# Two-layer trunk: bidirectional SSD mixer, short convolution and gated FFN

A Trainium2 kernel in Tile, and a series of changes to it. Each change is traced through the code, then its result is given.

Each of the two layers runs `mixer` and then `ffn` on a transposed activation of 1024 features by 256 tokens, held in four `h` tiles. Weights stream through `issue`, which splits each chunk into a high and a low F32R part, and `products` sums three matmuls per block in a PSUM tile of `ps_mm` or, for the down projection of `ffn`, of `ps_g`. In `mixer`, twelve `SILUS` pairs fill `feat`; twelve `TRIPLES` and sixteen output steps follow, and the sixteen heads, their products and the group norms are spread over these steps by slot numbers through `later`, `run` and `heads`. Tile orders writers and readers of each tile and gives out slots per tag. `te.put` additionally chains every TensorE instruction in code order, and `table` and `lut` order activation-table loads against their users.

## The inputs

The reference program's inputs, by name, type and shape:

~~~text
x: float32 [1, 256, 1024]
w_in: float32 [2, 1024, 6176]
conv_xbc_w: float32 [2, 3, 2048]
conv_xbc_b: float32 [2, 2048]
dt_bias_f: float32 [2, 16]
dt_bias_b: float32 [2, 16]
a_log_f: float32 [2, 16]
a_log_b: float32 [2, 16]
d_skip: float32 [2, 16]
ssd_norm_w: float32 [2, 1024]
sc_conv_w: float32 [2, 3, 1024]
w_out: float32 [2, 2048, 1024]
norm1_w: float32 [2, 1024]
norm2_w: float32 [2, 1024]
w_ffn_up: float32 [2, 1024, 5632]
ffn_conv_w: float32 [2, 3, 5632]
ffn_conv_b: float32 [2, 5632]
w_ffn_down: float32 [2, 2816, 1024]
final_norm_w: float32 [1024]
~~~

## The kernel

This version passes the check below.

~~~python
import itertools
from contextlib import ExitStack
import numpy as np
import concourse.bass as bass
import concourse.tile as tile
from concourse import mybir
from concourse._compat import with_exitstack
F32 = mybir.dt.float32
F32R = mybir.dt.float32r
AF = mybir.ActivationFunctionType
ALU = mybir.AluOpType
PSUM = bass.MemoryType.PSUM
P = 128
L = 256
D = 1024
DEPTH = 2
HEADS = 16
GROUPS = 4
HPG = HEADS // GROUPS
D_FF = 2816
NFF = D_FF // P
EPS = 1e-5
KD = D // P
KC = 4
_PARTS = [("n1", 8), ("cw", 48), ("cb", 16), ("dsk", 8), ("gn", 8), ("sw", 24), ("n2", 8),
          ("fw", 132), ("fb", 44), ("fin", 8)]
COL, NPAR = {}, 0
for _n, _c in _PARTS:
    COL[_n] = NPAR
    NPAR += _c
TRIPLES = [(t, i) for i in range(4) for t in ("c", "v", "b")]
SILUS = [("B", 0), ("z", 0), ("B", 1), ("z", 1), ("C", 0), ("z", 2), ("C", 1), ("z", 3)] + [("x", i) for i in range(4)]
IN_ORDER = SILUS + TRIPLES
IN_BASE = {"z": 0, "x": 1024, "B": 2048, "C": 2560, "b": 3104, "c": 4128, "v": 5152}
DT_BASE = 3072
_STARTS = (1, 3, 3, 7, 9, 11, 11, 15, 17, 19, 19, 21, 21, 23, 24, 24)
HEADS_AT = {_n: _STARTS.count(_n) for _n in _STARTS}
HEAD_LAG = 4
NORM_LAG = 4
ROWS_AHEAD = 2
STAGES_AT = (3, 5, 7, 9)
SPLIT_FROM = 7
NORMS = {"n1": D, "n2": D, "fin": D, "gn": 2 * P}
NU = 4
LNEXP, SILU = "natural_log_exp_and_others", "silu_and_others"
AHEAD = 4
WARM = 12
LAG = 6
TAIL = 4
@with_exitstack
def hybrid_trunk(ctx: ExitStack, tc: tile.TileContext, xT, w_in, w_dt, w_out, w_up, w_dn, w_dnt,
                 par, hpar, ident_d, masks_d, out):
    nc = tc.nc
    const = ctx.enter_context(tc.tile_pool(name="const", bufs=1))
    wp = ctx.enter_context(tc.tile_pool(name="wp", bufs=4))
    act = ctx.enter_context(tc.tile_pool(name="act", bufs=28))
    kb = ctx.enter_context(tc.tile_pool(name="kb", bufs=10))
    kc2 = ctx.enter_context(tc.tile_pool(name="kc2", bufs=8))
    tmp = ctx.enter_context(tc.tile_pool(name="tmp", bufs=2))
    one = ctx.enter_context(tc.tile_pool(name="one", bufs=1))
    dram = ctx.enter_context(tc.tile_pool(name="dram", bufs=2, space=bass.MemoryType.DRAM))
    ps_mm = ctx.enter_context(tc.tile_pool(name="ps_mm", bufs=4, space=PSUM))
    ps_g = ctx.enter_context(tc.tile_pool(name="ps_g", bufs=4, space=PSUM))
    v, s = nc.vector, nc.scalar
    class te:
        last = None
        @classmethod
        def put(cls, i):
            if cls.last is not None:
                after(i, cls.last)
            cls.last = i
        @classmethod
        def matmul(cls, *args, **kw):
            cls.put(nc.tensor.matmul(*args, **kw))
        @classmethod
        def transpose(cls, *args):
            cls.put(nc.tensor.transpose(*args))
    def hilo(full, hi, lo):
        s.copy(hi, full)
        v.tensor_tensor(out=lo, in0=full, in1=hi.bitcast(F32), op=ALU.subtract)
    plan = []
    for l in range(DEPTH):
        ins = [(w_in[l, i, c], KC, 256) for i in range(len(IN_ORDER)) for c in range(2)]
        plan += ins[:1] + [(w_dt[l], KD, 32)] + ins[1:]
        plan += [(w_out[l, p, c], KC, 256) for p, c in OUT_ORDER]
        for kind, i in FFN_ORDER:
            plan += [(w_up[l, i, c], KC, 256) for c in range(2)] if kind == "up" else [(w_dn[l, i], 1, 1024)]
        plan += [(w_dnt[l, p], TAIL, 256) for p in range(4)]
    split = []
    pos = [0]
    tab = {"load": None, "uses": []}
    def after(a, b):
        tc.add_manual_dep(a.ins, b.ins.name,
                          mybir.DependencyInfo(mybir.DependencyClass.NoSync, mybir.DependencyReason.DATA),
                          reason="order on the engine")
    def table(name):
        load = s.preload_act_table_set(name)
        for i in tab["uses"] or [x for x in [tab["load"]] if x is not None]:
            after(load, i)
        tab["load"], tab["uses"] = load, []
    def lut(*args, **kw):
        i = s.activation(*args, **kw)
        after(i, tab["load"])
        tab["uses"].append(i)
    def issue(halves=1, between=lambda: None):
        src, kc, cols = plan[len(split)]
        n = kc * cols
        raw = wp.tile([P, KC * 256], F32, name="raw")
        wh = wp.tile([P, KC * 256], F32R, name="wh", bufs=7)
        if cols == 32:
            nc.sync.dma_start(out=raw[:, :n], in_=src)
            r3 = raw[:, :n].rearrange("p (k c) -> p k c", k=kc)
            w4 = wh[:, :2 * n].rearrange("p (k i c) -> p k i c", k=kc, i=2)
            hilo(r3, w4[:, :, 0, :], w4[:, :, 1, :])
            split.append((wh, None, kc, cols))
            return
        wl = wp.tile([P, KC * 256], F32R, name="wl", bufs=7)
        for i in range(halves):
            o = slice(i * n // halves, (i + 1) * n // halves)
            nc.sync.dma_start(out=raw[:, o], in_=src[:, o])
            hilo(raw[:, o], wh[:, o], wl[:, o])
            if i == 0:
                between()
        split.append((wh, wl, kc, cols))
    def chunk():
        while len(split) < min(len(plan), pos[0] + 1 + AHEAD):
            issue()
        got = split[pos[0]]
        split[pos[0]] = None
        pos[0] += 1
        return got
    def k1(name, dt=F32):
        t = kb.tile([P, L], dt, name=name, tag="k1")
        return t
    def k2(name, dt=F32):
        t = kc2.tile([P, 2, L], dt, name=name, tag="k2")
        return t
    def parts(name, dt=F32R):
        t = act.tile([P, 2, L], dt, name=name, tag="act")
        return t
    def bank(name):
        t = ps_g.tile([P, 2, L], F32, name=name, tag="g")
        return t
    table(LNEXP)
    h = [const.tile([P, 2, L], F32, name=f"h{p}") for p in range(4)]
    pars = [const.tile([P, NPAR], F32, name=f"pars{l}") for l in range(DEPTH)]
    wn = [const.tile([P, len(NORMS), 8], F32, name=f"wn{l}") for l in range(DEPTH)]
    ones = const.tile([P, P], F32, name="ones")
    v.memset(ones, 1.0)
    def load(p):
        nc.sync.dma_start(out=h[p], in_=xT[:, 2 * p:2 * p + 2, :])
    s.dma_start(out=pars[0][:, 0:8], in_=par[0, :, 0:8])
    load(0)
    issue(2, lambda: load(1))
    load(2)
    load(3)
    issue()
    issue(2)
    s.dma_start(out=pars[0][:, 8:], in_=par[0, :, 8:])
    warm = bank("warm")
    for _ in range(WARM):
        te.matmul(warm[:, 0, 0:P], ones, ones, start=True, stop=True)
    eps = const.tile([P, 1], F32, name="eps")
    v.memset(eps, EPS)
    hp = const.tile([64, 2 * DEPTH], F32, name="hp")
    nc.gpsimd.dma_start(out=hp, in_=hpar)
    ident = const.tile([P, P], F32, name="ident")
    masks = const.tile([P, 2, P], F32, name="masks")
    ea = const.tile([64, DEPTH], F32, name="ea")
    def constants():
        nc.gpsimd.dma_start(out=ident, in_=ident_d)
        nc.gpsimd.dma_start(out=masks, in_=masks_d)
        for l in range(1, DEPTH):
            nc.gpsimd.dma_start(out=pars[l], in_=par[l])
        lut(ea, hp[:, DEPTH:2 * DEPTH], AF.Exp)
    def scaled(l):
        for i, (name, n) in enumerate(NORMS.items()):
            a = s.activation(wn[l][:, i], pars[l][:, COL[name]:COL[name] + 8], AF.Identity, scale=-0.5 / n)
            if l:
                after(a, tab["uses"][-1])
    def wc(l, name, j):
        return wn[l][:, list(NORMS).index(name), j:j + 1]
    def pc(l, name, j):
        return pars[l][:, COL[name] + j:COL[name] + j + 1]
    def products(ps, wts, xs, first, last, js=None):
        wh, wl, kc, cols = wts
        for kk in range(kc):
            xh, xl = xs[kk]
            for j in js or range(cols // P):
                o = kk * cols + j * P
                a, b = wh[:, o:o + P], wl[:, o:o + P]
                f = first and kk == 0
                e = last and kk == kc - 1
                te.matmul(ps[:, j, :], a, xh, start=f and j == 0, stop=False, skip_group_check=True)
                te.matmul(ps[:, j, :], a, xl, start=False, stop=False, skip_group_check=True)
                te.matmul(ps[:, j, :], b, xh, start=False, stop=e, skip_group_check=True)
    def pair(xs, extra=None):
        ps = ps_mm.tile([P, 2, L], F32, name="mm")
        n = len(xs)
        for k in range(0, n, KC):
            products(ps, chunk(), xs[k:k + KC], k == 0, k + KC >= n)
            if extra is not None:
                extra(k)
        return ps
    def squares(p, src, acc):
        sq = k2("sq")
        s.activation(sq, src, AF.Square)
        if p == 0:
            return sq
        r = k2("sqa")
        v.tensor_tensor(out=r, in0=acc, in1=sq, op=ALU.add)
        return r
    def halves_sum(sq):
        r = k1("sqh")
        v.tensor_tensor(out=r, in0=sq[:, 0, :], in1=sq[:, 1, :], op=ALU.add)
        return r
    def rstd(sq, n, name, sq_on):
        tot = bank(name)[:, 0, :]
        te.matmul(tot, ones, sq, start=True, stop=True)
        r = tmp.tile([P, L], F32, name="rs1") if name == "tot" else k1("grs")
        return newton(tot, n, k1("ry"), k1("rt"), r, sq_on)
    def newton(tot, n, y, t, r, sq_on=s):
        lut(y, tot, AF.Ln, scale=1.0 / n, bias=eps)
        lut(y, y, AF.Exp, scale=-0.5)
        if sq_on is v:
            v.tensor_tensor(out=t, in0=y, in1=y, op=ALU.mult)
        else:
            s.activation(t, y, AF.Square)
        v.scalar_tensor_tensor(out=t, in0=tot, scalar=n * EPS, in1=t, op0=ALU.add, op1=ALU.mult)
        v.scalar_tensor_tensor(out=r, in0=t, scalar=-3.0 * n, in1=y, op0=ALU.add, op1=ALU.mult)
        return r
    def weighted(l, name):
        xs = []
        for p in range(4):
            hi, lo = parts("hwh"), parts("hwl")
            for j in range(2):
                w = pc(l, name, 2 * p + j)
                s.activation(hi[:, j, :], h[p][:, j, :], AF.Identity, scale=w)
                v.scalar_tensor_tensor(out=lo[:, j, :], in0=h[p][:, j, :], scalar=w,
                                       in1=hi[:, j, :].bitcast(F32), op0=ALU.mult, op1=ALU.subtract)
                xs.append((hi[:, j, :], lo[:, j, :]))
        return xs
    def normed(l, name, r):
        xs = []
        for p in range(4):
            hi, lo, n = parts("nh"), parts("nl"), k2("nf")
            for j in range(2):
                v.scalar_tensor_tensor(out=n[:, j, :], in0=h[p][:, j, :], scalar=wc(l, name, 2 * p + j),
                                       in1=r, op0=ALU.mult, op1=ALU.mult)
            hilo(n, hi, lo)
            xs += [(hi[:, j, :], lo[:, j, :]) for j in range(2)]
        return xs
    def both(r):
        return bass.AP(r.tensor, r.offset, [r.ap[0], [0, 2], r.ap[1]])
    class Norm:
        def __init__(self, l, name):
            self.l, self.name = l, name
            self.raw = weighted(l, name)
            self.sq = None
            for p in range(4):
                self.sq = squares(p, h[p], self.sq)
        def scale(self):
            if self.l == 0 and self.name == "n1":
                scaled(0)
            self.r = rstd(halves_sum(self.sq), D, "tot", v)
            self.full = normed(self.l, self.name, self.r)
        def whole(self):
            return pair(self.full)
        def take(self, ps, early):
            if not early:
                return [ps[:, 0, :], ps[:, 1, :]]
            u = k2("u")
            v.scalar_tensor_tensor(out=u, in0=ps, scalar=-0.5 / D, in1=both(self.r), op0=ALU.mult, op1=ALU.mult)
            return [u[:, 0, :], u[:, 1, :]]
        def pairs(self, extra=None):
            ps = [pair(self.raw, extra), pair(self.raw, lambda k: self.scale() if k == 0 else None)]
            for x in ps:
                yield self.take(x, True)
            for n in itertools.count(2):
                yield self.take(pair(self.raw if n < NU else self.full), n < NU)
    def conv(u, w0, w1, w2):
        acc = k1("cacc")
        s.activation(acc, u, AF.Identity, scale=w1)
        v.scalar_tensor_tensor(out=acc[:, 1:L], in0=u[:, 0:L - 1], scalar=w0, in1=acc[:, 1:L],
                               op0=ALU.mult, op1=ALU.add)
        v.scalar_tensor_tensor(out=acc[:, 0:L - 1], in0=u[:, 1:L], scalar=w2, in1=acc[:, 0:L - 1],
                               op0=ALU.mult, op1=ALU.add)
        return acc
    def taps(l, name, j, n):
        return [pc(l, name, i * n + j) for i in range(3)]
    def discretise(l, nm):
        ps = bank("dtp")
        wh = None
        def dots(k0):
            nonlocal wh
            if wh is None:
                wh = chunk()[0]
            for k in range(k0, k0 + KC):
                xh, xl = nm.raw[k]
                te.matmul(ps[0:64, 0, :], wh[:, k * 64:k * 64 + 64], xh, start=k == 0, stop=False, skip_group_check=True)
                te.matmul(ps[0:32, 0, :], wh[:, k * 64:k * 64 + 32], xl, start=False, stop=k == KD - 1,
                          skip_group_check=True)
        yield dots
        def row(name, dt=F32):
            return k1(name, dt)[0:64, 0:P]
        vv, q, z, z2, rl, a, cs = [row(n) for n in ("dv", "dq", "dz", "dz2", "drl", "da", "dcs")]
        rows = [one.tile([P, P], F32, name=f"rows{i}") for i in range(2)]
        blk = [slice(c * P, (c + 1) * P) for c in range(2)]
        qd = [slice(c * 32, (c + 1) * 32) for c in range(4)]
        src = k1("dsum")[0:32, :]
        s.copy(src, ps[32:64, 0, :])
        v.tensor_tensor(out=src, in0=src, in1=ps[0:32, 0, :], op=ALU.add)
        for c in range(2):
            v.scalar_tensor_tensor(out=vv[qd[c], :], in0=src[:, blk[c]], scalar=-0.5 / D, in1=nm.r[0:32, blk[c]],
                                   op0=ALU.mult, op1=ALU.mult)
        s.activation(q, vv, AF.Abs, bias=hp[:, l:l + 1])
        s.activation(rl, vv, AF.Relu, bias=hp[:, l:l + 1])
        lut(q, q, AF.Exp, scale=-1.0)
        yield
        v.tensor_scalar(out=z2, in0=q, scalar1=2.0, scalar2=None, op0=ALU.add)
        v.reciprocal(out=z, in_=z2)
        v.tensor_tensor(out=z, in0=z, in1=q, op=ALU.mult)
        v.tensor_tensor(out=z2, in0=z, in1=z, op=ALU.mult)
        yield
        v.tensor_scalar(out=q, in0=z2, scalar1=2.0 / 15, scalar2=None, op0=ALU.mult)
        for i in (13, 11, 9, 7, 5, 3):
            v.scalar_tensor_tensor(out=q, in0=q, scalar=2.0 / i, in1=z2, op0=ALU.add, op1=ALU.mult)
        v.scalar_tensor_tensor(out=q, in0=q, scalar=2.0, in1=z, op0=ALU.add, op1=ALU.mult)
        yield
        dt, rs = rows[0][0:64, :], row("drs")
        v.tensor_tensor(out=dt, in0=q, in1=rl, op=ALU.add)
        v.tensor_scalar(out=a, in0=dt, scalar1=ea[:, l:l + 1], scalar2=-1.0, op0=ALU.mult, op1=ALU.mult)
        v.tensor_tensor_scan(cs, ones[0:64, :], a, 0.0, ALU.mult, ALU.add)
        v.tensor_tensor_scan(rs[:, ::-1], ones[0:64, :], a[:, ::-1], 0.0, ALU.mult, ALU.add)
        yield
        keep = tc.keep_in_program_order
        keep(s.activation(rows[0][64:128, :], cs, AF.Identity, scale=-1.0))
        keep(s.activation(rows[1][0:64, :], rs, AF.Identity, scale=-1.0))
        keep(s.activation(rows[1][64:96, :], cs[qd[0], :], AF.Identity, scale=-1.0, bias=cs[qd[0], P - 1:P]))
        keep(s.activation(rows[1][96:128, :], rs[qd[1], :], AF.Identity, scale=-1.0, bias=rs[qd[1], 0:1]))
        dcs = dram.tile([HEADS, 2, L], F32, name="dcs")
        for c in range(2):
            for i, t in enumerate((cs, rs)):
                nc.gpsimd.dma_start(out=dcs[:, i, blk[c]], in_=t[32 * c + 16 * i:32 * c + 16 * i + 16, :])
        yield
        tp = bank("tp")[:, 0, :]
        for i in range(2):
            te.transpose(tp[:, blk[i]], rows[i], ident)
        tok = one.tile([P, L], F32, name="tok")
        s.copy(tok, tp)
        gt = one.tile([P, 2, HEADS], F32, name="gtok")
        def two(o):
            return bass.AP(tok.tensor, tok.offset + o, [tok.ap[0], [48, 2], [1, HEADS]])
        lut(gt, two(192), AF.Exp)
        v.tensor_tensor(out=gt, in0=gt, in1=two(0), op=ALU.mult)
        er = row("der")
        lut(er[qd[0], :], rs[qd[0], :], AF.Exp)
        lut(er[qd[1], :], cs[qd[1], :], AF.Exp)
        der = dram.tile([HEADS, L], F32, name="der")
        for c in range(2):
            nc.gpsimd.dma_start(out=der[:, blk[c]], in_=er[16 + 16 * c:32 + 16 * c, :])
        yield dcs, der, tok, gt
    def diag(t):
        return bass.AP(t.tensor, t.offset, [t.ap[0], [3 * P, 2], [1, P]])
    def group(l, g, xs, bt, ct, gt):
        tp = bank("xp").rearrange("p j l -> p (j l)")
        for c in range(2):
            for j in range(2):
                te.transpose(tp[:, c * L + j * P:c * L + (j + 1) * P], xs[g][:, j, c * P:(c + 1) * P], ident)
        xt = tmp.tile([P, 512], F32, name="xt")
        s.copy(xt, tp)
        sp = bank("sp").rearrange("p j l -> p (j l)")
        bb, cc = bt[g // 2][:, g % 2, :], ct[g // 2][:, g % 2, :]
        for c in range(2):
            te.matmul(sp[:, c * L:(c + 1) * L], bb[:, c * P:(c + 1) * P], cc, start=True, stop=True)
        sm = tmp.tile([P, 2, 2, P], F32, name="sm")
        so = tmp.tile([P, 2, P], F32, name="so")
        for i in range(2):
            v.tensor_tensor(out=sm[:, i], in0=diag(sp), in1=both(masks[:, i, :]), op=ALU.mult)
        s.copy(so, sp[:, P:3 * P].rearrange("p (c x) -> p c x", c=2))
        xg = tmp.tile([P, 2, HPG, 64], F32, name="xg")
        gg = gt[:, :, HPG * g:HPG * (g + 1)]
        v.tensor_tensor(out=xg, in0=xt.rearrange("p (c f x) -> p c f x", c=2, f=HPG),
                        in1=bass.AP(gg.tensor, gg.offset, list(gg.ap) + [[0, 64]]), op=ALU.mult)
        return xt, sm, so, xg
    def head(hd, bc, tok, grp):
        sm = grp[1]
        hb = HEADS + hd
        def col(c, q, hx):
            return tok[:, 64 * q + 32 * c + hx:64 * q + 32 * c + hx + 1]
        e, e2, w = [k1(n).rearrange("p (c x) -> p c x", c=2) for n in ("e", "e2", "w")]
        m = tmp.tile([P, 2, P], F32, name="m", bufs=7)
        for i, (t, hx) in enumerate(((e, hd), (e2, hb))):
            for c in range(2):
                s.activation(t[:, c, :], bc[:, i, c * P:(c + 1) * P], AF.Identity, bias=col(c, 1 + i, hx))
        v.tensor_tensor(out=e, in0=e, in1=e2, op=ALU.min)
        lut(e, e, AF.Exp)
        for c in range(2):
            s.activation(w[:, c, :], sm[:, 0, c, :], AF.Identity, scale=col(c, 0, hd))
            v.scalar_tensor_tensor(out=w[:, c, :], in0=sm[:, 1, c, :], scalar=col(c, 0, hb), in1=w[:, c, :],
                                   op0=ALU.mult, op1=ALU.add)
        v.tensor_tensor(out=m, in0=e, in1=w, op=ALU.mult)
        return m
    def group_out(grp, ms, pys):
        xt, _, so, xg = grp
        for f in range(0, HPG, 2):
            for c in range(2):
                for i in range(2):
                    te.matmul(pys[f // 2][64 * i:64 * i + 64, 0, c * P:(c + 1) * P],
                              xt[:, c * L + (f + i) * 64:c * L + (f + i + 1) * 64], ms[f + i][:, c, :],
                              start=True, stop=True, skip_group_check=True)
        for f in range(0, HPG, 2):
            for c in range(2):
                te.matmul(pys[f // 2][:, 1, (1 - c) * P:(2 - c) * P], xg[:, c, f:f + 2, :].rearrange("p f x -> p (f x)"),
                          so[:, c, :], start=True, stop=True, skip_group_check=True)
    def mixer(l):
        nm = Norm(l, "n1")
        dts = discretise(l, nm)
        dots = next(dts)
        feat = {}
        us_of = nm.pairs(dots)
        for n, (t, i) in enumerate(SILUS):
            us = next(us_of)
            if n == 0:
                next(dts)
                if l == 0:
                    constants()
                table(SILU)
            dst = parts(f"{t}{i}", F32)
            for j in range(2):
                if t == "z":
                    lut(dst[:, j, :], us[j], AF.Silu)
                    continue
                ch = {"x": 0, "B": 8, "C": 12}[t] + 2 * i + j
                acc = conv(us[j], *taps(l, "cw", ch, 16))
                lut(dst[:, j, :], acc, AF.Silu, bias=pc(l, "cb", ch))
            feat[t, i] = dst
            if l == 0 and n == 3:
                scaled(1)
            if n in STAGES_AT:
                next(dts)
        table(LNEXP)
        xs = [feat["x", i] for i in range(4)]
        bt = [feat["B", i] for i in range(2)]
        ct = [feat["C", i] for i in range(2)]
        mix = [None] * 16
        state = {"hd": 0, "due": []}
        def later(slot, f):
            state["due"].append((slot, f))
        def run(slot):
            while any(x[0] <= slot for x in state["due"]):
                i = next(i for i, x in enumerate(state["due"]) if x[0] <= slot)
                state["due"].pop(i)[1](slot)
        def products_of(hd, grp, m):
            def f(slot):
                state["ms"].append(m)
                if hd % HPG < HPG - 1:
                    return
                pys = [bank("py") for _ in range(2)]
                group_out(grp, state["ms"], pys)
                state["ms"] = []
                g = hd // HPG
                for j, py in enumerate(pys):
                    t = k1("yo")
                    er = state["er"].pop(0)
                    v.tensor_tensor(out=t, in0=py[:, 1, :], in1=er, op=ALU.mult)
                    v.scalar_tensor_tensor(out=xs[g][:, j, :], in0=xs[g][:, j, :], scalar=pc(l, "dsk", 2 * g + j),
                                           in1=py[:, 0, :], op0=ALU.mult, op1=ALU.add)
                    v.tensor_tensor(out=xs[g][:, j, :], in0=xs[g][:, j, :], in1=t, op=ALU.add)
                v.tensor_tensor(out=xs[g], in0=xs[g], in1=feat["z", g], op=ALU.mult)
                sq = k2("sq")
                s.activation(sq, xs[g], AF.Square)
                v.tensor_tensor(out=sq[:, 0, :], in0=sq[:, 0, :], in1=sq[:, 1, :], op=ALU.add)
                later(slot + NORM_LAG, lambda slot: group_norm(g, sq[:, 0, :]))
            return f
        def group_norm(g, sq):
            r = rstd(sq, 2 * P, "gt", s)
            for j in range(2):
                v.scalar_tensor_tensor(out=xs[g][:, j, :], in0=xs[g][:, j, :], scalar=wc(l, "gn", 2 * g + j), in1=r,
                                       op0=ALU.mult, op1=ALU.mult)
            state["ready"].append((2 * g, xs[g]))
        def load_rows(upto):
            while state["rows"] <= min(upto, HEADS - 1):
                hd = state["rows"]
                bc = kc2.tile([P, 2, L], F32, name="bc", tag="bc", bufs=4)
                r = dcs[hd]
                nc.gpsimd.dma_start(out=bc, in_=bass.AP(r.tensor, r.offset, [[0, P]] + list(r.ap)))
                state["bc"].append(bc)
                if hd % 2:
                    e = kb.tile([P, L], F32, name="er", tag="er", bufs=3)
                    r = der[hd - 1:hd + 1]
                    nc.gpsimd.dma_start(out=e, in_=bass.AP(r.tensor, r.offset, [[L, 2], [0, 64], [1, L]]))
                    state["er"].append(e)
                state["rows"] += 1
        def heads(slot):
            for _ in range(HEADS_AT.get(slot, 0)):
                hd = state["hd"]
                load_rows(hd + ROWS_AHEAD)
                if hd % HPG == 0:
                    state["grp"] = group(l, hd // HPG, xs, bt, ct, gtok)
                state["hd"] += 1
                later(slot + HEAD_LAG, products_of(hd, state["grp"], head(hd, state["bc"].pop(0), tok, state["grp"])))
        def split_next():
            if state["ready"]:
                k, y = state["ready"].pop(state["ready"].index(max(state["ready"], key=lambda x: (x[0] >= 8, -x[0]))))
                hi, lo = parts("mixh"), parts("mixl")
                hilo(y, hi, lo)
                for j in range(2):
                    mix[k + j] = (hi[:, j, :], lo[:, j, :])
        state.update(ready=[], rows=0, bc=[], er=[], ms=[])
        cur = {}
        for n, (t, i) in enumerate(TRIPLES):
            ps = nm.whole()
            if n == 0:
                dcs, der, tok, gtok = next(dts)
                load_rows(ROWS_AHEAD)
            run(2 * n + 1)
            if t == "c":
                cur["c"] = tmp.tile([P, 2, L], F32, name="sc_c", bufs=1)
                s.copy(cur["c"], ps)
            elif t == "v":
                cv = k2("cv")
                v.tensor_tensor(out=cv, in0=ps, in1=cur["c"], op=ALU.mult)
                cur["y"] = [conv(cv[:, j, :], *taps(l, "sw", 2 * i + j, 8)) for j in range(2)]
            else:
                y = parts("sy", F32)
                for j in range(2):
                    v.tensor_tensor(out=y[:, j, :], in0=ps[:, j, :], in1=cur["y"][j], op=ALU.mult)
                state["ready"].append((8 + 2 * i, y))
            heads(2 * n + 1)
            if n >= SPLIT_FROM:
                split_next()
        open_ps = {}
        for n, (p, c) in enumerate(OUT_ORDER, 2 * len(TRIPLES)):
            split_next()
            if c == 0:
                open_ps[p] = ps_mm.tile([P, 2, L], F32, name="mm")
            k0 = (8 + 4 * c) % 16
            products(open_ps[p], chunk(), mix[k0:k0 + KC], c == 0, c == 3)
            run(n)
            heads(n)
            if c == 3:
                v.tensor_tensor(out=h[p], in0=h[p], in1=open_ps[p], op=ALU.add)
    def ffn(l):
        us_of = Norm(l, "n2").pairs()
        acts, acc = [], []
        for kind, i in FFN_ORDER:
            if kind == "down":
                if i == 0:
                    acc = [bank("dn") for _ in range(4)]
                wh, wl, _, _ = chunk()
                for p in range(4):
                    products(acc[p], (wh[:, p * 256:], wl[:, p * 256:], 1, 256), acts[i:i + 1], i == 0, False)
                continue
            us = next(us_of)
            if i == 0:
                table(SILU)
            g = conv(us[0], *taps(l, "fw", i, 2 * NFF))
            u = conv(us[1], *taps(l, "fw", NFF + i, 2 * NFF))
            sg = k1("sg")
            lut(sg, g, AF.Silu, bias=pc(l, "fb", i))
            if i % 2 == 0:
                hi, lo, a = parts("acth"), parts("actl"), k2("af")
            v.scalar_tensor_tensor(out=a[:, i % 2, :], in0=u, scalar=pc(l, "fb", NFF + i), in1=sg,
                                   op0=ALU.add, op1=ALU.mult)
            if i % 2 == 1:
                hilo(a, hi, lo)
                acts += [(hi[:, j, :], lo[:, j, :]) for j in range(2)]
        for p in range(4):
            wts = chunk()
            if l < DEPTH - 1 or p < 3:
                products(acc[p], wts, acts[NFF - TAIL:], False, True)
                v.tensor_tensor(out=h[p], in0=h[p], in1=acc[p], op=ALU.add)
            if l < DEPTH - 1:
                continue
            o = parts("o", F32)
            final["hw"].append(o)
            if p < 3:
                final["sq"] = squares(p, h[p], final.get("sq"))
                for j in range(2):
                    s.activation(o[:, j, :], h[p][:, j, :], AF.Identity, scale=wc(0, "fin", 2 * p + j))
                continue
            final["sqs"] = [halves_sum(final["sq"])]
            for j in range(2):
                products(acc[p], wts, acts[NFF - TAIL:], False, True, (j,))
                if j == 0:
                    for q in range(3):
                        turned(q)
                v.tensor_tensor(out=h[p][:, j, :], in0=h[p][:, j, :], in1=acc[p][:, j, :], op=ALU.add)
                sq = k1("sqj")
                s.activation(sq, h[p][:, j, :], AF.Square)
                final["sqs"].append(sq)
                v.tensor_scalar(out=o[:, j, :], in0=h[p][:, j, :], scalar1=wc(0, "fin", 2 * p + j), scalar2=None,
                                op0=ALU.mult)
        table(LNEXP)
    final = {"turn": [], "hw": []}
    def turned(p):
        if p % 2 == 0:
            final["turn"] += [ps_mm.tile([P, 2, L], F32, name="mm") for _ in range(2)]
        for j in range(2):
            for c in range(2):
                t = final["turn"][2 * (p // 2) + c]
                te.transpose(t[:, p % 2, j * P:(j + 1) * P], final["hw"][p][:, j, c * P:(c + 1) * P], ident)
    for l in range(DEPTH):
        mixer(l)
        ffn(l)
    tot = bank("tot")[:, 0, 0:2]
    sqs = final["sqs"]
    for j, sq in enumerate(sqs):
        for c in range(2):
            te.matmul(tot[:, c:c + 1], sq[:, c * P:(c + 1) * P], ones[:, 0:1],
                      start=j == 0 and c == 0, stop=j == len(sqs) - 1, skip_group_check=True)
    turned(3)
    r = newton(tot, D, *[one.tile([P, 2], F32, name=n) for n in ("gry", "grt", "grs")])
    for i in range(2):
        for c in range(2):
            t = final["turn"][2 * i + c]
            o = parts("fo", F32)
            if c == 0:
                s.activation(o, t, AF.Identity, scale=r[:, c:c + 1])
            else:
                v.tensor_scalar(out=o, in0=t, scalar1=r[:, c:c + 1], scalar2=None, op0=ALU.mult)
            (nc.sync if c else s).dma_start(out=out[c * P:(c + 1) * P, i * 512:(i + 1) * 512],
                                            in_=o.rearrange("p j l -> p (j l)"))
OUT_ORDER = [(p, c) for c in range(4) for p in range(4)]
FFN_ORDER = []
for _i in range(NFF):
    FFN_ORDER += [("up", _i)] + ([("down", _i - LAG)] if 0 <= _i - LAG < NFF - TAIL else [])
FFN_ORDER += [("down", _i) for _i in range(NFF - LAG, NFF - TAIL)]
def _pairs(w, kt):
    k, c = w.shape
    return w.reshape(kt, P, c // 256, 256).transpose(2, 1, 0, 3).reshape(c // 256, P, kt * 256)
def _chunks(w, kt):
    k, c = w.shape
    return w.reshape(kt // KC, KC, P, c // 256, 256).transpose(3, 0, 2, 1, 4).reshape(c // 256, kt // KC, P, KC * 256)
def _feat(a):
    return a.reshape(-1, P).T
def kernel(**inputs):
    import concourse.bacc as _bacc
    from concourse.bass_utils import run_bass_kernel_spmd as _run
    f = {k: np.asarray(a) for k, a in inputs.items()}
    x = f["x"][0]
    arrays = {"xT": x.T.reshape(KD, P, L).transpose(1, 0, 2)}
    w_in = f["w_in"]
    arrays["w_in"] = np.stack([
        np.concatenate([_chunks(w_in[l, :, IN_BASE[t] + 256 * i:IN_BASE[t] + 256 * (i + 1)], KD) for t, i in IN_ORDER])
        for l in range(DEPTH)])
    arrays["w_dt"] = w_in[:, :, DT_BASE:DT_BASE + 32].reshape(DEPTH, KD, P, 32).transpose(0, 2, 1, 3).reshape(DEPTH, P, KD * 32)
    w_out = f["w_out"]
    arrays["w_out"] = np.stack([
        _chunks(np.concatenate([w_out[l, D:], w_out[l, :D]]), 2 * KD) for l in range(DEPTH)])
    w_up = f["w_ffn_up"]
    arrays["w_up"] = np.stack([
        _chunks(w_up[l].reshape(D, 2, NFF, P).transpose(0, 2, 1, 3).reshape(D, 2 * D_FF), KD) for l in range(DEPTH)])
    w_dn = f["w_ffn_down"].reshape(DEPTH, NFF, P, D)
    arrays["w_dn"] = w_dn[:, :NFF - TAIL]
    arrays["w_dnt"] = np.stack([_pairs(w_dn[l, NFF - TAIL:].reshape(TAIL * P, D), TAIL) for l in range(DEPTH)])
    par = []
    for l in range(DEPTH):
        par.append(np.concatenate([
            _feat(f["norm1_w"][l]), _feat(f["conv_xbc_w"][l]), _feat(f["conv_xbc_b"][l]),
            _feat(np.repeat(f["d_skip"][l], 64)), _feat(f["ssd_norm_w"][l]), _feat(f["sc_conv_w"][l]),
            _feat(f["norm2_w"][l]), _feat(f["ffn_conv_w"][l]), _feat(f["ffn_conv_b"][l]),
            _feat(f["final_norm_w"])], axis=1))
    arrays["par"] = np.stack(par)
    arrays["hpar"] = np.stack(
        [np.concatenate([f["dt_bias_f"][l], f["dt_bias_b"][l]] * 2) for l in range(DEPTH)]
        + [np.concatenate([f["a_log_f"][l], f["a_log_b"][l]] * 2) for l in range(DEPTH)], axis=1)
    arrays["ident"] = np.eye(P, dtype=np.float32)
    up = np.triu(np.ones((P, P), np.float32))
    arrays["masks"] = np.stack([up, up.T], axis=1)
    nc = _bacc.Bacc("TRN2", target_bir_lowering=False, num_devices=1)
    feeds, args = {}, []
    for name, a in arrays.items():
        a = np.ascontiguousarray(a)
        feeds[f"in_{name}_dram"] = a
        args.append(nc.dram_tensor(f"in_{name}_dram", a.shape, mybir.dt.from_np(a.dtype), kind="ExternalInput").ap())
    args.append(nc.dram_tensor("out_0_dram", (L, D), F32, kind="ExternalOutput").ap())
    with tile.TileContext(nc) as tc:
        hybrid_trunk(tc, *args)
    r = _run(nc, [feeds], core_ids=[0])
    return r.results[0]["out_0_dram"][None]
~~~

## The check

Each version is built for the chip and then run in the instruction-level simulator with its race detector on. The run must end, and the outputs must be finite and agree with the reference within bounds. A version can fail by a data race (a PSUM bank conflict among them), a semaphore race, a deadlock, NaN or inf, wrong values, a read of memory that it has not written, or a refusal by the build. The simulator fills memory that was never written with NaN and refuses most reads of bytes that still belong to an earlier tile. Tile gives a tile its slot at its first write; tiles of one tag take their slots in the order in which the code first writes them, while other ready work may be reordered; a deadlock over slots is found when the kernel is built.

## Change 1, to the kernel above

~~~diff
--- before.py
+++ after.py
@@ -44,6 +44,7 @@
 NU = 4
 LNEXP, SILU = "natural_log_exp_and_others", "silu_and_others"
 AHEAD = 4
+ACT1, ACT2 = 13, 10
 WARM = 12
 LAG = 6
 TAIL = 4
@@ -53,8 +54,9 @@
     nc = tc.nc
     const = ctx.enter_context(tc.tile_pool(name="const", bufs=1))
     wp = ctx.enter_context(tc.tile_pool(name="wp", bufs=4))
-    act = ctx.enter_context(tc.tile_pool(name="act", bufs=28))
-    kb = ctx.enter_context(tc.tile_pool(name="kb", bufs=10))
+    act = ctx.enter_context(tc.tile_pool(name="act", bufs=ACT1))
+    act2 = ctx.enter_context(tc.tile_pool(name="act2", bufs=ACT2))
+    kb = ctx.enter_context(tc.tile_pool(name="kb", bufs=12))
     kc2 = ctx.enter_context(tc.tile_pool(name="kc2", bufs=8))
     tmp = ctx.enter_context(tc.tile_pool(name="tmp", bufs=2))
     one = ctx.enter_context(tc.tile_pool(name="one", bufs=1))
@@ -389,7 +391,7 @@
         def col(c, q, hx):
             return tok[:, 64 * q + 32 * c + hx:64 * q + 32 * c + hx + 1]
         e, e2, w = [k1(n).rearrange("p (c x) -> p c x", c=2) for n in ("e", "e2", "w")]
-        m = tmp.tile([P, 2, P], F32, name="m", bufs=7)
+        m = tmp.tile([P, 2, P], F32, name="m", bufs=5)
         for i, (t, hx) in enumerate(((e, hd), (e2, hb))):
             for c in range(2):
                 s.activation(t[:, c, :], bc[:, i, c * P:(c + 1) * P], AF.Identity, bias=col(c, 1 + i, hx))
@@ -401,17 +403,15 @@
                                    op0=ALU.mult, op1=ALU.add)
         v.tensor_tensor(out=m, in0=e, in1=w, op=ALU.mult)
         return m
-    def group_out(grp, ms, pys):
+    def head_out(hd, grp, m, py):
         xt, _, so, xg = grp
-        for f in range(0, HPG, 2):
+        i, f = hd % 2, hd % HPG
+        for c in range(2):
+            te.matmul(py[64 * i:64 * i + 64, 0, c * P:(c + 1) * P], xt[:, c * L + f * 64:c * L + (f + 1) * 64],
+                      m[:, c, :], start=True, stop=True, skip_group_check=True)
+        if i == 0:
             for c in range(2):
-                for i in range(2):
-                    te.matmul(pys[f // 2][64 * i:64 * i + 64, 0, c * P:(c + 1) * P],
-                              xt[:, c * L + (f + i) * 64:c * L + (f + i + 1) * 64], ms[f + i][:, c, :],
-                              start=True, stop=True, skip_group_check=True)
-        for f in range(0, HPG, 2):
-            for c in range(2):
-                te.matmul(pys[f // 2][:, 1, (1 - c) * P:(2 - c) * P], xg[:, c, f:f + 2, :].rearrange("p f x -> p (f x)"),
+                te.matmul(py[:, 1, (1 - c) * P:(2 - c) * P], xg[:, c, f:f + 2, :].rearrange("p f x -> p (f x)"),
                           so[:, c, :], start=True, stop=True, skip_group_check=True)
     def mixer(l):
         nm = Norm(l, "n1")
@@ -453,25 +453,24 @@
                 state["due"].pop(i)[1](slot)
         def products_of(hd, grp, m):
             def f(slot):
-                state["ms"].append(m)
-                if hd % HPG < HPG - 1:
-                    return
-                pys = [bank("py") for _ in range(2)]
-                group_out(grp, state["ms"], pys)
-                state["ms"] = []
-                g = hd // HPG
-                for j, py in enumerate(pys):
+                if hd % 2 == 0:
+                    state["py"] = bank("py")
+                py = state["py"]
+                head_out(hd, grp, m, py)
+                g, j = hd // HPG, (hd % HPG) // 2
+                if hd % 2 == 1:
                     t = k1("yo")
                     er = state["er"].pop(0)
                     v.tensor_tensor(out=t, in0=py[:, 1, :], in1=er, op=ALU.mult)
                     v.scalar_tensor_tensor(out=xs[g][:, j, :], in0=xs[g][:, j, :], scalar=pc(l, "dsk", 2 * g + j),
                                            in1=py[:, 0, :], op0=ALU.mult, op1=ALU.add)
                     v.tensor_tensor(out=xs[g][:, j, :], in0=xs[g][:, j, :], in1=t, op=ALU.add)
-                v.tensor_tensor(out=xs[g], in0=xs[g], in1=feat["z", g], op=ALU.mult)
-                sq = k2("sq")
-                s.activation(sq, xs[g], AF.Square)
-                v.tensor_tensor(out=sq[:, 0, :], in0=sq[:, 0, :], in1=sq[:, 1, :], op=ALU.add)
-                later(slot + NORM_LAG, lambda slot: group_norm(g, sq[:, 0, :]))
+                if hd % HPG == HPG - 1:
+                    v.tensor_tensor(out=xs[g], in0=xs[g], in1=feat["z", g], op=ALU.mult)
+                    sq = k2("sq")
+                    s.activation(sq, xs[g], AF.Square)
+                    v.tensor_tensor(out=sq[:, 0, :], in0=sq[:, 0, :], in1=sq[:, 1, :], op=ALU.add)
+                    later(slot + NORM_LAG, lambda slot: group_norm(g, sq[:, 0, :]))
             return f
         def group_norm(g, sq):
             r = rstd(sq, 2 * P, "gt", s)
@@ -507,7 +506,7 @@
                 hilo(y, hi, lo)
                 for j in range(2):
                     mix[k + j] = (hi[:, j, :], lo[:, j, :])
-        state.update(ready=[], rows=0, bc=[], er=[], ms=[])
+        state.update(ready=[], rows=0, bc=[], er=[])
         cur = {}
         for n, (t, i) in enumerate(TRIPLES):
             ps = nm.whole()
~~~

The change cuts `act` to 13 slots, adds a 10-slot `act2` pool, gives `kb` 12 slots and `m` five, and replaces `group_out` by a per-head `head_out`. Two things are to be checked: whether the slots of `act` suffice for all tiles that `parts` keeps alive at once, and whether each `py` bank keeps its even head's results until the odd head's are read.

`parts` draws every tile from `act` under one tag; nothing draws from `act2`. First writes come in this order: eight `hwh`/`hwl`, eight `nh`/`nl`, then `feat` as `SILUS` lists it: B0, z0, B1, z1, C0, z2, C1, z3, x0 to x3. The first eight go free after the fourth pair (`NU = 4`). The `nh`/`nl` tiles are read by every `nm.whole()` up to triple ("b", 3). Eight plus B0, z0, B1, z1 and C0 fill 13 slots, so z2 waits.

`te.put` keeps PE work in code order. After the first triple, `heads(1)` calls `group`, whose transposes read `xs[0]`, which is x0, ahead of the second triple. x0 gets its slot only after z2. So the `nh`/`nl` tiles keep their eight slots, B0, B1 and C0 wait for matmuls behind those transposes, and z0 and z1 for head products further on. The circle is closed.

In a `py` bank the even head writes `[0:64, 0]` and `[:, 1]`, the odd head `[64:128, 0]`. These regions are disjoint and each product is complete in one matmul, so that place holds.

Verdict: it deadlocks.

Result: the version deadlocked.

~~~text
DeadlockException: Deadlock detected!
Tile z2_701 (needed by I-702, InstActivation from kernel.py::104) is waiting for a slot of tag 'act' of pool 'act' (bufs=13); all of that tag's slots are held by B0_404, B1_483, C0_629, nh_322, nh_329, nh_336, nh_343, nl_323, nl_330, nl_337, nl_344, z0_417, z1_557.
Tile bc_1358 (needed by I-1359, InstDMACopy from kernel.py::486) is waiting for a slot of tag 'bc' (without tag= or offset=, a tile's tag is its name) of pool 'kc2' (bufs=4); all of that tag's slots are held by bc_1226, bc_1228, bc_1232, bc_1339.
Tile wh_1407 (needed by I-1410, InstTensorCopy from kernel.py::81) is waiting for a slot of tag 'wh' (without tag= or offset=, a tile's tag is its name) of pool 'wp' (bufs=7); all of that tag's slots are held by wh_1080, wh_1110, wh_1153, wh_1183, wh_1270, wh_1300, wh_1377.
[cut]
~~~

## Change 2, to the kernel above

~~~diff
--- before.py
+++ after.py
@@ -389,7 +389,7 @@
         def col(c, q, hx):
             return tok[:, 64 * q + 32 * c + hx:64 * q + 32 * c + hx + 1]
         e, e2, w = [k1(n).rearrange("p (c x) -> p c x", c=2) for n in ("e", "e2", "w")]
-        m = tmp.tile([P, 2, P], F32, name="m", bufs=7)
+        m = tmp.tile([P, 2, P], F32, name="m", bufs=5)
         for i, (t, hx) in enumerate(((e, hd), (e2, hb))):
             for c in range(2):
                 s.activation(t[:, c, :], bc[:, i, c * P:(c + 1) * P], AF.Identity, bias=col(c, 1 + i, hx))
~~~

The change lowers the slots of the `m` tile in `head` from seven to five. Two things are to be checked: whether `group_out` can always release a group's `m` tiles without waiting for a later head whose `m` has no slot, and whether heads waiting for an `m` slot leave enough `k1` slots in `kb` for the work that must come first.

`group_out` is reached when a group's last head, started at slot 7, 15, 21 or 24, falls due `HEAD_LAG = 4` later: slots 11, 19, 25 and 28. Before group g's call, the earlier calls have freed 4g `m` tiles, so five slots serve heads up to 4g+4, and the call reads heads 4g to 4g+3. Ahead of it in the `te.put` chain stand pairs, the PE work of `discretise` and `group`, norm sums and, from slot 24, output products of `mix[8:16]`. None reads a later head's `m`, so each group frees its four.

Heads run further ahead only before slot 25: heads 13, 14 and 15 start at 23, 24 and 24 while heads 8 to 12 hold the five `m` slots. Each waiting head has `e`, `e2` and `w`, nine of ten `k1` slots even before `min` frees `e2`. The last convolution's `cacc` tiles and group 1's `ry`, `rt` and `grs` precede head 13 in tag order and need no waiting `m`. `group_out` itself takes no `k1` tile; `yo` follows it. So heads 8 to 11 release four `m` slots, and three suffice.

Verdict: it passes the check.

Result: the version passed the check.

## Change 3, on top of change 2

~~~diff
--- before.py
+++ after.py
@@ -401,17 +401,15 @@
                                    op0=ALU.mult, op1=ALU.add)
         v.tensor_tensor(out=m, in0=e, in1=w, op=ALU.mult)
         return m
-    def group_out(grp, ms, pys):
+    def head_out(hd, grp, m, py):
         xt, _, so, xg = grp
-        for f in range(0, HPG, 2):
+        i, f = hd % 2, hd % HPG
+        for c in range(2):
+            te.matmul(py[64 * i:64 * i + 64, 0, c * P:(c + 1) * P], xt[:, c * L + f * 64:c * L + (f + 1) * 64],
+                      m[:, c, :], start=True, stop=True, skip_group_check=True)
+        if i == 0:
             for c in range(2):
-                for i in range(2):
-                    te.matmul(pys[f // 2][64 * i:64 * i + 64, 0, c * P:(c + 1) * P],
-                              xt[:, c * L + (f + i) * 64:c * L + (f + i + 1) * 64], ms[f + i][:, c, :],
-                              start=True, stop=True, skip_group_check=True)
-        for f in range(0, HPG, 2):
-            for c in range(2):
-                te.matmul(pys[f // 2][:, 1, (1 - c) * P:(2 - c) * P], xg[:, c, f:f + 2, :].rearrange("p f x -> p (f x)"),
+                te.matmul(py[:, 1, (1 - c) * P:(2 - c) * P], xg[:, c, f:f + 2, :].rearrange("p f x -> p (f x)"),
                           so[:, c, :], start=True, stop=True, skip_group_check=True)
     def mixer(l):
         nm = Norm(l, "n1")
@@ -453,25 +451,24 @@
                 state["due"].pop(i)[1](slot)
         def products_of(hd, grp, m):
             def f(slot):
-                state["ms"].append(m)
-                if hd % HPG < HPG - 1:
-                    return
-                pys = [bank("py") for _ in range(2)]
-                group_out(grp, state["ms"], pys)
-                state["ms"] = []
-                g = hd // HPG
-                for j, py in enumerate(pys):
+                if hd % 2 == 0:
+                    state["py"] = bank("py")
+                py = state["py"]
+                head_out(hd, grp, m, py)
+                g, j = hd // HPG, (hd % HPG) // 2
+                if hd % 2 == 1:
                     t = k1("yo")
                     er = state["er"].pop(0)
                     v.tensor_tensor(out=t, in0=py[:, 1, :], in1=er, op=ALU.mult)
                     v.scalar_tensor_tensor(out=xs[g][:, j, :], in0=xs[g][:, j, :], scalar=pc(l, "dsk", 2 * g + j),
                                            in1=py[:, 0, :], op0=ALU.mult, op1=ALU.add)
                     v.tensor_tensor(out=xs[g][:, j, :], in0=xs[g][:, j, :], in1=t, op=ALU.add)
-                v.tensor_tensor(out=xs[g], in0=xs[g], in1=feat["z", g], op=ALU.mult)
-                sq = k2("sq")
-                s.activation(sq, xs[g], AF.Square)
-                v.tensor_tensor(out=sq[:, 0, :], in0=sq[:, 0, :], in1=sq[:, 1, :], op=ALU.add)
-                later(slot + NORM_LAG, lambda slot: group_norm(g, sq[:, 0, :]))
+                if hd % HPG == HPG - 1:
+                    v.tensor_tensor(out=xs[g], in0=xs[g], in1=feat["z", g], op=ALU.mult)
+                    sq = k2("sq")
+                    s.activation(sq, xs[g], AF.Square)
+                    v.tensor_tensor(out=sq[:, 0, :], in0=sq[:, 0, :], in1=sq[:, 1, :], op=ALU.add)
+                    later(slot + NORM_LAG, lambda slot: group_norm(g, sq[:, 0, :]))
             return f
         def group_norm(g, sq):
             r = rstd(sq, 2 * P, "gt", s)
@@ -507,7 +504,7 @@
                 hilo(y, hi, lo)
                 for j in range(2):
                     mix[k + j] = (hi[:, j, :], lo[:, j, :])
-        state.update(ready=[], rows=0, bc=[], er=[], ms=[])
+        state.update(ready=[], rows=0, bc=[], er=[])
         cur = {}
         for n, (t, i) in enumerate(TRIPLES):
             ps = nm.whole()
~~~

The change replaces `group_out`, which ran once per group of four heads, by `head_out`, which runs per head and fills one `py` bank per pair of heads. Two things are to be checked: whether each `start=True` matmul leaves results already in that `py` bank intact, and whether the four `ps_g` slots suffice while `py` stays open between the two heads.

A `py` tile is `[P, 2, L]` in F32, 2 KiB per partition, one bank. The even head writes `py[0:64, 0]` and then `py[:, 1]`; the odd head writes `py[64:128, 0]`. These regions are disjoint, and each 128-column block is one complete matmul. The PSUM page of the Trainium skill states that such a start clears the written-bits of the whole bank on the quadrants written, while unwritten bytes keep their data and stay readable. No matmul into `py` has `start=False`, so no cleared bit is consulted, and all results stay until VectorE reads them.

Even heads fall due at slots 5, 7, 13, 15, 21, 23, 25 and 28, odd ones at 7, 11, 15, 19, 23, 25, 27 and 28, in head order, so one `py` is open at a time. Between such slots come `xp` and `sp` at 9, 17 and 21 and `gt` at 15 and 23. Heads 8 and 9 see all three: four banks in four slots. `xp` and `sp` drain into `xt`, `sm` and `so`, whose two slots wait only for the group two back, finished earlier in the chain. `gt` drains through `newton`. None waits for the open `py`.

Verdict: it passes the check.

Result: the version passed the check.

## Change 4, on top of change 3

~~~diff
--- before.py
+++ after.py
@@ -463,12 +463,11 @@
                     v.scalar_tensor_tensor(out=xs[g][:, j, :], in0=xs[g][:, j, :], scalar=pc(l, "dsk", 2 * g + j),
                                            in1=py[:, 0, :], op0=ALU.mult, op1=ALU.add)
                     v.tensor_tensor(out=xs[g][:, j, :], in0=xs[g][:, j, :], in1=t, op=ALU.add)
-                if hd % HPG == HPG - 1:
-                    v.tensor_tensor(out=xs[g], in0=xs[g], in1=feat["z", g], op=ALU.mult)
-                    sq = k2("sq")
-                    s.activation(sq, xs[g], AF.Square)
-                    v.tensor_tensor(out=sq[:, 0, :], in0=sq[:, 0, :], in1=sq[:, 1, :], op=ALU.add)
-                    later(slot + NORM_LAG, lambda slot: group_norm(g, sq[:, 0, :]))
+                v.tensor_tensor(out=xs[g], in0=xs[g], in1=feat["z", g], op=ALU.mult)
+                sq = k2("sq")
+                s.activation(sq, xs[g], AF.Square)
+                v.tensor_tensor(out=sq[:, 0, :], in0=sq[:, 0, :], in1=sq[:, 1, :], op=ALU.add)
+                later(slot + NORM_LAG, lambda slot: group_norm(g, sq[:, 0, :]))
             return f
         def group_norm(g, sq):
             r = rstd(sq, 2 * P, "gt", s)
~~~

The change removes the `hd % HPG == HPG - 1` test, so the `z` multiply, the squares and the scheduling of `group_norm` run in every call of `f`. Two things are to be checked: whether `xs[g]` is multiplied by `feat["z", g]` exactly once, after both halves are complete, and whether `state["ready"]` receives exactly one finished entry per group from `group_norm`.

For group 0, `f` is called for heads 0, 1, 2 and 3 at slots 5, 7, 7 and 11. Each call now executes `v.tensor_tensor(out=xs[g], in0=xs[g], in1=feat["z", g], op=ALU.mult)` over both halves, in place. Half 0 receives its head outputs at head 1, half 1 at head 3. So the x term is multiplied by z four times in either half. The head outputs of half 0 carry z three times, from heads 1, 2 and 3, and those of half 1 once. The gate must act once on a finished sum.

Each call also does `later(slot + NORM_LAG, ...)`, so `group_norm` for group 0 runs at slots 9, 11, 11 and 15. At 11 the two norms stand in `due` before head 3, so three norms scale `xs[0]` before half 1 is complete. `state["ready"]` gets four entries (0, `xs[0]`) instead of one, and `split_next` writes `mix[0]` and `mix[1]` from each in turn. This second fault comes after the first, since head 0 multiplies at slot 5 and the earliest norm is at 9. The output projection adds these wrong values to `h`.

Verdict: it gives wrong values.

Result: the version gave wrong values.

~~~text
output 0 (1, 256, 1024): relative error 1.084e+00 (under 2e-2 is asked for); farthest at (0, 245, 510): -95.09359741210938 for 91.45309448242188
~~~

## Change 5, on top of change 3

~~~diff
--- before.py
+++ after.py
@@ -44,6 +44,7 @@
 NU = 4
 LNEXP, SILU = "natural_log_exp_and_others", "silu_and_others"
 AHEAD = 4
+ACT1, ACT2 = 14, 10
 WARM = 12
 LAG = 6
 TAIL = 4
@@ -53,8 +54,9 @@
     nc = tc.nc
     const = ctx.enter_context(tc.tile_pool(name="const", bufs=1))
     wp = ctx.enter_context(tc.tile_pool(name="wp", bufs=4))
-    act = ctx.enter_context(tc.tile_pool(name="act", bufs=28))
-    kb = ctx.enter_context(tc.tile_pool(name="kb", bufs=10))
+    act = ctx.enter_context(tc.tile_pool(name="act", bufs=ACT1))
+    act2 = ctx.enter_context(tc.tile_pool(name="act2", bufs=ACT2))
+    kb = ctx.enter_context(tc.tile_pool(name="kb", bufs=12))
     kc2 = ctx.enter_context(tc.tile_pool(name="kc2", bufs=8))
     tmp = ctx.enter_context(tc.tile_pool(name="tmp", bufs=2))
     one = ctx.enter_context(tc.tile_pool(name="one", bufs=1))
~~~

The change sets `act` to 14 slots instead of 28, opens a pool `act2` with 10 slots, and raises `kb` from 10 slots to 12. Two things are to be checked: whether the pools fit in SBUF with the larger `kb`, and whether the slots of `act` suffice for all tiles of `nm.raw`, `nm.full`, `feat` and the other `parts` users that must be alive together.

An `act` tile is `[P, 2, L]` in F32, 2 KiB per partition, so going from 28 to 14 slots gives back 28 KiB. Two further `k1` slots of 1 KiB cost 2 KiB, and no tile is drawn from `act2`. The need per partition falls by 26 KiB, so the pools fit.

`parts` writes tiles in this order: eight of `nm.raw`, eight of `nm.full`, then `feat` as B0, z0, B1, z1, C0, z2, C1, z3, x0 to x3. `nm.raw` is finished after the fourth pair (`NU = 4`). `nm.full` is read by `nm.whole()` until the last triple. Eight of `nm.full` and six of `feat`, B0 to z2, hold all 14 slots, and C1 waits.

On PE, `te.put` keeps code order, and `heads(1)` places the transposes of `xs[0]`, which is x0, between the first and second triple. x0 is written after C1 and z3, so those transposes cannot start. Behind them stand the triples that would free `nm.full`, the `sp` matmuls that read B0, B1 and C0, and the head products that precede the reads of z0, z1 and z2. All 14 holders wait behind x0, which waits behind C1.

Verdict: it deadlocks.

Result: the version deadlocked.

~~~text
DeadlockException: Deadlock detected!
Tile C1_773 (needed by I-778, InstActivation from kernel.py::104) is waiting for a slot of tag 'act' of pool 'act' (bufs=14); all of that tag's slots are held by B0_404, B1_483, C0_629, nh_322, nh_329, nh_336, nh_343, nl_323, nl_330, nl_337, nl_344, z0_417, z1_557, z2_701.
Tile bc_1358 (needed by I-1359, InstDMACopy from kernel.py::486) is waiting for a slot of tag 'bc' (without tag= or offset=, a tile's tag is its name) of pool 'kc2' (bufs=4); all of that tag's slots are held by bc_1226, bc_1228, bc_1232, bc_1339.
Tile wh_1407 (needed by I-1410, InstTensorCopy from kernel.py::81) is waiting for a slot of tag 'wh' (without tag= or offset=, a tile's tag is its name) of pool 'wp' (bufs=7); all of that tag's slots are held by wh_1080, wh_1110, wh_1153, wh_1183, wh_1270, wh_1300, wh_1377.
[cut]
~~~
